# A change to a kernel

A Trainium2 kernel in raw Bass. Each change is traced through the code before it is run; then its result is given, and at the end why.

## The inputs

From the reference program:

~~~python
D_MODEL = 1024
BATCH = 1
SEQ = 256
DEPTH = 1
DEC_BATCH = 8
DEC_SEQ = 1
PAST_LEN = 2048
PAGE_SIZE = 128
BRANCH_W = D_MODEL // 2
SWA_HEAD_DIM = 64
SWA_HEADS = BRANCH_W // SWA_HEAD_DIM
SWA_KV_HEADS = 2
WINDOW = 128
SWA_BLOCK = 128
GDN_HEAD_DIM = 128
GDN_HEADS = BRANCH_W // GDN_HEAD_DIM
CONV_WIDTH = 4
GDN_CHUNK = 64
MEM_LEN = 256
MEM_HEADS = 4
MEM_HEAD_DIM = BRANCH_W // MEM_HEADS
N_BRANCH = 3
N_EXPERTS = 32
TOP_K = 4
D_FF = D_MODEL
SWIGLU_LIMIT = 7.0
SWIGLU_ALPHA = 1.702
MOE_BLOCK = 128
EPS = 1e-6
SWA_Q_W = SWA_HEADS * SWA_HEAD_DIM
SWA_KV_W = SWA_KV_HEADS * SWA_HEAD_DIM
GDN_W = GDN_HEADS * GDN_HEAD_DIM
GDN_CONV_W = 3 * GDN_W
MEM_W = MEM_HEADS * MEM_HEAD_DIM
GATE_W = N_BRANCH * D_MODEL
IN_SPLITS = (SWA_Q_W, SWA_KV_W, SWA_KV_W, GDN_W, GDN_W, GDN_W, GDN_W, GDN_HEADS, GDN_HEADS, MEM_W, GATE_W)
IN_WIDTH = sum(IN_SPLITS)
IN_OFFSETS = tuple(int(o) for o in np.cumsum(IN_SPLITS)[:-1])
kernel_name = 'hybrid_swa_gdn_mem_moe_step'
~~~

The reference program's inputs, by name, type and shape:

~~~text
x_prompt: float32 [1, 256, 1024]
x_sample: float32 [8, 1, 1024]
cache_swa_k: float32 [1, 8, 128, 2, 64]
cache_swa_v: float32 [1, 8, 128, 2, 64]
state_gdn: float32 [1, 8, 4, 128, 128]
state_conv: float32 [1, 8, 3, 1536]
cache_mem_k: float32 [1, 8, 256, 4, 128]
cache_mem_v: float32 [1, 8, 256, 4, 128]
mem_prompt: float32 [1, 256, 1024]
ln1_gain: float32 [1, 1024]
w_in: float32 [1, 1024, 6408]
q_norm_swa: float32 [1, 64]
k_norm_swa: float32 [1, 64]
swa_sinks: float32 [1, 8]
conv_w: float32 [1, 4, 1536]
a_log: float32 [1, 4]
dt_bias: float32 [1, 4]
gdn_norm: float32 [1, 128]
q_norm_mem: float32 [1, 128]
k_norm_mem: float32 [1, 128]
mem_norm: float32 [1, 1024]
w_mem_kv: float32 [1, 1024, 1024]
w_branch: float32 [1, 3, 512, 1024]
w_out: float32 [1, 1024, 1024]
ln2_gain: float32 [1, 1024]
w_router: float32 [1, 1024, 32]
b_router: float32 [1, 32]
w_mlp1: float32 [1, 32, 1024, 2048]
b_mlp1: float32 [1, 32, 2048]
w_mlp2: float32 [1, 32, 1024, 1024]
b_mlp2: float32 [1, 32, 1024]
~~~

## The kernel

This version passes the check below. Parts that the changes do not touch are left out, as marked.

~~~python
from contextlib import ExitStack
import concourse.bass as bass
from concourse import mybir
F32 = mybir.dt.float32
BF16 = mybir.dt.bfloat16
I32 = mybir.dt.int32
U32 = mybir.dt.uint32
ALU = mybir.AluOpType
ACT = mybir.ActivationFunctionType
AX = mybir.AxisListType.X
P = 128
D = 1024
KD = D // P
NP_TOK = 256
NB = 8
T = NP_TOK + NB
EPS = 1e-6
NEG = -1e30
HD_S, H_S, KV_S, WIN = 64, 8, 2, 128
HD_G, H_G = 128, 4
HD_M, H_M, MEM = 128, 4, 256
N_EXP, TOP_K = 32, 4
LIMIT, ALPHA = 7.0, 1.702
SLOTS, SLOT = 12, 2048
PRE_SLOTS = 8
BLK = 64
EXTRA = 16
N_ITEM = N_EXP + EXTRA + 2
N_BLK = -(-T // BLK)
CONV_FLAT = 3 + NP_TOK + 4 * NB
OFF_Z, OFF_AB, OFF_QM, OFF_GATE = 2304, 2816, 2824, 3336
BRANCHES = (0, 1, 2)
TOK = [(0, P), (P, P), (2 * P, NB)]
INVERSE = [
# ... lines 35 to 56 left out
INV_COPIES = sum(step[3][0] == "copy" for step in INVERSE)
def inverse_out(s, c):
    copies = sum(step[3][0] == "copy" for step in INVERSE[:s])
    if INVERSE[s][3][0] == "copy":
        return ("inv_act", copies + 1) if c else ("inv", 2 * s - copies + 1)
    return "inv", 2 * s - copies + 1 + c
CHAINS = {
# ... lines 64 to 93 left out
PRIMED = ("put", "y_evac")
def build_layer(nc, A, O):
    with ExitStack() as ctx:
        build_program(nc, ctx, A, O)
def build_program(nc, ctx, A, O):
    sems, signalled = {}, {}
    where = {name: (chain, i) for chain, steps in CHAINS.items() for i, (name, _) in enumerate(steps)}
    def handle(name):
        if name not in sems:
            sems[name] = ctx.enter_context(nc.semaphore(name))
        return sems[name]
    def sem(name):
        if name not in where:
            return handle(name)
        chain, i = where[name]
        signalled[name] = signalled.get(name, 0) + 1
        for before_it, count in CHAINS[chain][:i]:
            assert signalled.get(before_it, 0) == count, (name, before_it)
        assert signalled[name] <= CHAINS[chain][i][1], name
        return handle(chain)
    def at(name, n):
        if name not in where:
            return handle(name), n + (name in PRIMED)
        chain, i = where[name]
        return handle(chain), sum(count for _, count in CHAINS[chain][:i]) + n
    made = {}
    def link(eng, name, ins):
        made[name] = made.get(name, 0) + 1
        ins.then_inc(sem(name), 1)
        eng.wait_ge(*at(name, made[name]))
    ring = ctx.enter_context(nc.sbuf_tensor("ring", [P, SLOTS, SLOT], F32))
    ARENA = 28632
    arena = ctx.enter_context(nc.sbuf_tensor("arena", [P, ARENA], F32))
    top = [0]
    def take(n):
        top[0] += n
        assert top[0] <= ARENA, top[0]
        return arena[:, top[0] - n:top[0]]
    def cols(region, a, n):
        return region[:, a:a + n]
    def grid(v, n):
        return v.rearrange("p (k n) -> p k n", n=n)
# ... lines 136 to 170 left out
    G = grid(G_flat, T)
# ... lines 172 to 195 left out
    B = [ctx.enter_context(nc.psum_tensor(f"bank{i}", [P, 512], F32)) for i in range(8)]
    LN1, LN2, LNM, C_GDN, C_QM, C_QS, C_KS, C_CONV = 0, 8, 16, 24, 25, 26, 27, 28
    w_in, w_mkv, w_br, w_out = A["w_in"][0], A["w_mem_kv"][0], A["w_branch"][0], A["w_out"][0]
    def columns(w, a):
        return [(0, SLOT, 256, w[:, a:a + 256].rearrange("(k p) n -> p k n", p=P))]
    pieces = [columns(w_in, OFF_QM + 256 * i) for i in range(2)]
    PC_MKV = len(pieces)
    pieces += [columns(w_mkv, 256 * i) for i in range(4)]
    PC_IN = len(pieces)
    pieces += [columns(w_in, 256 * i) for i in range(OFF_Z // 256)]
    N_PROJ = len(pieces)
    PC_LATE = {}
    def late_pieces(first, end):
        for i in range(first, end):
            PC_LATE[i] = len(pieces)
            pieces.append(columns(w_in, OFF_Z + 256 * i if i < 2 else OFF_GATE + 256 * (i - 2)))
    late_pieces(0, 8)
    PC_SWA = len(pieces)
# ... lines 214 to 216 left out
    PC_STATE = len(pieces)
# ... lines 218 to 220 left out
    PC_BR = {}
    def branch_pieces(n):
        PC_BR[n] = len(pieces)
        v = w_br[n].rearrange("(c p) d -> p c d", p=P)
        return [[(0, SLOT, 512, v[:, :, 512 * i:512 * i + 512])] for i in range(2)]
    pieces += branch_pieces(BRANCHES[0])
    mk, mv = (A[name][0].rearrange("b (c m) h d -> m (b c) (h d)", m=P) for name in ("cache_mem_k", "cache_mem_v"))
    PC_MK = len(pieces)
    pieces += [[(0, SLOT, 512, mk[:, 4 * i:4 * i + 4, :])] for i in range(4)]
    pieces += branch_pieces(BRANCHES[1])
    PC_MV = len(pieces)
    pieces += [[(0, SLOT, 512, mv[:, 4 * i:4 * i + 4, :])] for i in range(4)]
    pieces += branch_pieces(BRANCHES[2])
    PC_OUT = len(pieces)
    pieces += [columns(w_out, 256 * i) for i in range(4)]
    N_PRE = len(pieces)
    ODD_FREE = [("o_ready", 1), ("ms_q", 1), ("o_ready", 1), ("ms_o_ps", 8)]
# ... lines 238 to 251 left out
    def slot(i):
        return ring[:, i % PRE_SLOTS, :]
    def has_landed(eng, i):
        eng.wait_ge(landed[i % PRE_SLOTS], landed_at[i])
    odd_landed = [sem(f"odd_landed{q}") for q in range(4)]
    odd_first_landed = sem("odd_first_landed")
    def first_slot(p):
        return (N_PRE + p) % PRE_SLOTS
    def first_landed(eng, pair, u, p):
        s = first_slot(p)
        if p == 0:
            if u:
                eng.wait_ge(odd_first_landed, (pair + 1) * 16)
            else:
                eng.wait_ge(landed[s], (pair + 1) * 16 + landed_pre[s])
        elif p % 2 == 0:
            eng.wait_ge(landed[s], (pair * 2 + (u + 1)) * 16 + landed_pre[s])
    def first_piece(u, p):
        if u and p < 2:
            return odd_first_home[:, SLOT * p:SLOT * p + SLOT]
        return ring[:, first_slot(p), :]
    def second_landed(eng, pair, u, q):
        eng.wait_ge(odd_landed[q] if u else landed[PRE_SLOTS + q], (pair + 1) * 16)
    def second_piece(u, q):
        return odd_home[q] if u else ring[:, PRE_SLOTS + q, :]
    OB = [(B[5], B[6], B[7]), (B[0], B[1], B[2])]
    LATE_BANKS = [2, 3, 0, 1, 3, 4, 5, 7, 6, 7, 6, 7, 0, 1, 6, 7, 6] + [1 + (n + 1) % 2 for n in range(17, 23)] + [7, 3, 3, 3, 3]
    n_store = [0]
    MEM_BANKS = (5, 7, 2, 3)
    HN = [4, 5, 8, 4]
    HN_BASE = [0, 4, 9, 17]
# ... lines 283 to 317 left out
    OUTER_BANKS = [4, 5, 6, 7, 0, 1, 2, 4]
# ... lines 319 to 337 left out
    xg = grid(cols(region_cv, 0, 1024), 2 * BLK)
    h_sb = cols(region_cv, 1024, 1024)
# ... lines 340 to 354 left out
    def tmp(place, n):
        used_tmp[place] += n
        return arena[:, used_tmp[place] - n:used_tmp[place]]
# ... lines 358 to 367 left out
    def moe(n):
        used_cols[0] += n
        assert used_cols[0] <= at_homes - at_mem
        return cols(region_mem, used_cols[0] - n, n)
# ... lines 372 to 379 left out
    def bc(v, n):
        return v.unsqueeze(len(v.shape)).broadcast_to([*v.shape, n])
    def mid(v, n):
        return v.unsqueeze(1).broadcast_to([v.shape[0], n, v.shape[1]])
    @block.sync
    def _(sp):
# ... lines 386 to 395 left out
        def load_first(e, u, p):
            s = first_slot(p)
            home = odd_first_home if u and p == 0 else ring[:, s:s + 2, :].rearrange("p s n -> p (s n)")
            sp.dma_start(home, w1[bass.ds(e, 1), p // 2, :, :].rearrange("e p n -> p (e n)")).then_inc(
                odd_first_landed if u and p == 0 else landed[s], 16)
        def load_second(e, u, q):
            sp.dma_start(second_piece(u, q), w2[bass.ds(e, 1), 2 * (q % 2) + q // 2, :, :].rearrange("e p n -> p (e n)")).then_inc(
                odd_landed[q] if u else landed[PRE_SLOTS + q], 16)
        def first_start(e, item, u):
            sp.wait_ge(*at("mm1", item * 8 - 16 + 2))
            load_first(e, u, 0)
        def first_rest(e, item, u):
            for p in range(2, 8, 2):
                sp.wait_ge(*at("mm1", item * 8 - 8 + (p + 2)))
                load_first(e, u, p)
        def second_matrix(e, item, u):
            for q in range(4):
                sp.wait_ge(*at("mm2", item * 4 - 8 + (q + 1)))
                load_second(e, u, q)
# ... lines 415 to 432 left out
        AHEAD = 4
# ... lines 434 to 467 left out
    def _(pool):
        def step(ins):
            link(pool, "pool_step", ins)
        step(pool.memset(arena[:, 0:3 * P], 1.0))
        step(pool.affine_select(out=ident, in_=ident, compare_op=ALU.is_equal, fill=0.0, base=0,
                                pattern=[[-1, P]], channel_multiplier=1))
        pool.nop().then_inc(sem("const_ready"), 1)
        step(pool.memset(arena[:, at_early:at_early + 3 * P], 1.0))
        step(pool.affine_select(out=tri_incl, in_=tri_incl, compare_op=ALU.is_ge, fill=0.0, base=0,
# ... lines 477 to 506 left out
        def spread(v, n):
            return v.broadcast_to([P, n])
# ... lines 509 to 515 left out
        def store(dst, src):
            pool.dma_start(dst, src).then_inc(sem("stored"), 16)
            n_store[0] += 1
# ... lines 519 to 525 left out
        pool.wait_ge(*at("stored", 16 * n_store[0]))
        pool.nop().then_inc(sem("memkv_stored"), 1)
        pool.wait_ge(*at("conv_rows_ready", 3))
        store(O["conv_p"][0, 0], cso[0:3, :])
        store(O["conv_s"][0].rearrange("b j n -> (b j) n"), cso[3:27, :])
        pool.wait_ge(*at("stored", 16 * n_store[0]))
        pool.nop().then_inc(sem("conv_stored"), 1)
        pool.wait_ge(*at("swa_rows_ready", 2))
        store(O["swa_kp"][0, 0].rearrange("w k d -> w (k d)"), kv_nat[:, 2 * P:3 * P])
# ... lines 535 to 537 left out
        pool.wait_ge(*at("stored", 16 * n_store[0]))
        pool.nop().then_inc(sem("swa_stored"), 1)
        pool.wait_ge(*at("gdn_state_ready", 1))
        store(O["gdn_p"][0, 0].rearrange("h k v -> k h v"), s_one)
# ... lines 542 to 544 left out
        pool.wait_ge(*at("stored", 16 * n_store[0]))
        pool.nop().then_inc(sem("gdn_stored"), 1)
        pool.wait_ge(*at("merged", 24))
        for g in range(4):
# ... lines 549 to 555 left out
    def _(pe):
        def mm(out, lhsT, rhs, start=True, stop=True):
            return nc.tensor.matmul(out, lhsT, rhs, start=start, stop=stop, skip_group_check=True)
        def tr(out, in_):
            n = in_.shape[0]
            return nc.tensor.transpose(out, in_, ident[0:n, 0:n])
        def stay_awake(bank, n, width=512):
            for _ in range(n):
                mm(bank[:, 0:width], ones, xT_flat[:, 0:width])
# ... lines 565 to 567 left out
        def evacuated(k):
            return at("x_evac", k) if k <= 5 else at("x_late", k - 5)
# ... lines 570 to 596 left out
        def project(i, half, n, rhs):
            if half == 0:
                has_landed(pe, i)
            if n >= 4:
                pe.wait_ge(*at("proj_evac", n - 3))
            w = grid(slot(i), 256)
            for k in range(KD):
                if n == 0:
                    pe.wait_ge(*at("hT_ready", k + 1))
                ins = mm(B[n % 4][:, 0:T], w[:, k, P * half:P * half + P], rhs[:, k, :], start=(k == 0), stop=(k == KD - 1))
            ins.then_inc(sem("proj"), 1)
        def late(n, after=None, blocks=range(KD), scores=None):
            if blocks[0] == 0:
                has_landed(pe, PC_LATE[n // 2])
# ... lines 611 to 616 left out
            for k in blocks:
                ins = mm(B[LATE_BANKS[n]][:, 0:T], w[:, k, a:a + P], hT[:, k, :], start=(k == 0), stop=(k == KD - 1))
            if blocks[-1] == KD - 1:
                ins.then_inc(sem("late_ps"), 1)
        def branch(j, chunks=range(8)):
            for d in chunks:
                i = PC_BR[BRANCHES[j]] + d // 4
                has_landed(pe, i)
                w = grid(slot(i), 512)
                m = 8 * j + d
                if m >= 4:
                    pe.wait_ge(*at("merged", m - 3))
                for c in range(4):
                    ins = mm(B[4 + m % 4][:, 0:T], w[:, c, P * (d % 4):P * (d % 4) + P], oT[:, 4 * BRANCHES[j] + c, :],
                             start=(c == 0), stop=(c == 3))
                ins.then_inc(sem("branch"), 1)
        def norm_sums(s, lhsT, squares=G_flat):
            pe.wait_ge(*at("hn_sq", s + 1))
            for i in range(HN[s]):
                if i >= 4 or s:
                    pe.wait_ge(*at("hn_rt", max(HN_BASE[s], HN_BASE[s] + i - 3) if i >= 4 else HN_BASE[s]))
                mm(B[4 + i % 4][:, 0:T], lhsT, squares[:, T * i:T * i + T]).then_inc(sem("hn_ss"), 1)
# ... lines 639 to 649 left out
        for n in range(4, 12):
# ... lines 651 to 653 left out
            w = grid(slot(i), 256)
            for k in range(KD):
                ins = mm(B[n % 4][:, 0:256], memTn[:, k, P * c:P * c + P], w[:, k, :], start=(k == 0), stop=(k == KD - 1))
            ins.then_inc(sem("proj"), 1)
        pe.wait_ge(*at("const_ready", 3))
# ... lines 659 to 664 left out
        pe.wait_ge(*at("hn_rt", 4))
        for k in range(KD):
            ins = mm(B[4][0:8, 0:T], w_ab[:, k, :], hT[:, k, :], start=(k == 0), stop=(k == KD - 1))
        ins.then_inc(sem("ab_ps"), 1)
        pe.wait_ge(*at("proj_evac", 28))
# ... lines 670 to 717 left out
        def mm_scores(i, bank):
            h, q = i // 2, i % 2
            return mm(bank[:, 0:256], qm[:, h, P * q:P * q + P], KmT[:, h, :])
        def mm_turn(i, bank):
            tr(bank[:, 0:P], mm_s[:, i, 0:P])
            return tr(bank[:, P:2 * P], mm_s[:, i, P:2 * P])
        def mm_values(i):
            h, q = i // 2, i % 2
            pe.wait_ge(*at("mm_pT", i + 1))
            if q == 0 and h >= 2:
                pe.wait_ge(*at("mm_o", h - 1))
            for c in range(2):
                ins = mm(B[4 + h % 2][:, P * q:P * q + P], Vm[:, c, P * h:P * h + P], mm_pT[:, i % 2, P * c:P * c + P],
                         start=(c == 0), stop=(c == 1))
            ins.then_inc(sem("mm_o_ps"), 1)
# ... lines 733 to 744 left out
        def sw_scores(i, bank):
            r = HD_S * (i % 2)
            q, k = qsk[r:r + HD_S, i // 2, :], k_dup[r:r + HD_S, i // 4, :]
            mm(bank[:, 0:P], q[:, 0:P], k[:, 0:P])
            return mm(bank[:, P:3 * P], q[:, P:2 * P], k[:, 0:2 * P])
        def sw_turn(i, bank):
            for c in range(3):
                ins = tr(bank[:, P * c:P * c + P], sw_s3[:, i, P * c:P * c + P])
            return ins
        def sw_values(i):
            r, v = HD_S * (i % 2), HD_S * (i // 4)
            pe.wait_ge(*at("sw_pT", i + 1))
            if i % 2 == 0 and i >= 4:
                pe.wait_ge(*at("sw_o", i // 2 - 1))
            out = B[4 + (i // 2) % 2][r:r + HD_S, :]
            mm(out[:, 0:P], kv_nat[:, v:v + HD_S], sw_pT[:, i % 2, 0:P])
            mm(out[:, P:2 * P], kv_nat[:, v:v + HD_S], sw_pT[:, i % 2, P:2 * P], stop=False)
            mm(out[:, P:2 * P], kv_nat[:, P + v:P + v + HD_S], sw_pT[:, i % 2, 2 * P:3 * P],
               start=False).then_inc(sem("sw_o_ps"), 1)
        attend("sw", 8, ((10, None, None), (11, None, None), (12, None, 7), (13, None, 8)), sw_scores, sw_values, sw_turn)
        late(14, after=10, blocks=range(0, 2))
# ... lines 766 to 787 left out
        late(16, after=14)
# ... lines 789 to 855 left out
        def per_head(bank, left, right, name, **kw):
            for h in range(H_G):
                ins = mm(bank[:, P * h:P * h + P], left(h), right(h), **kw)
            if name:
                ins.then_inc(sem(name), 1)
# ... lines 861 to 875 left out
        for h in range(H_G):
            mm(B[5][:, P * h:P * h + P], s_one[:, h, :], q_dec[:, h, :], stop=False)
            ins = mm(B[5][:, P * h:P * h + P], v_new[:, h, :], intra[:, 4 + h, :], start=False)
        ins.then_inc(sem("gd_o1"), 1)
        per_head(B[2], lambda h: k_dec[:, 4 + h, :], lambda h: v_new[:, h, :], "gd_s2")
# ... lines 881 to 898 left out
        late(25, after=24)
# ... lines 900 to 902 left out
        late(26, after=25)
# ... lines 904 to 913 left out
        late(27, after=26, blocks=range(4, 8))
# ... lines 915 to 957 left out
        def router_round(i):
            pe.wait_ge(*at("x1", 4 * i + 4))
            for k in range(4 * i, 4 * i + 4):
                g = 32 * (k % 4)
                ins = mm(B[5][g:g + 32, 0:T], w_rt[:, k, :], xT[:, k, :], start=(i == 0), stop=(i == 1))
            ins.then_inc(sem("lg_ps"), 1)
        def square_round(i):
            pe.wait_ge(*at("ln_sq", 4 * i + 6))
            for k in range(4 * i, 4 * i + 4):
                g = 32 * (k % 4)
                ins = mm(B[6][g:g + 32, 0:T], ones[:, 0:32], G[:, k, :], start=(i == 0), stop=(i == 1))
            ins.then_inc(sem("sq_ps"), 1)
        def rows_of_h2(c, j):
            a, n = TOK[c]
            pe.wait_ge(*at("gain_x", 4 * j + 4))
            for k in range(4):
                ins = tr(B[H2_BANKS[c][j]][0:n, P * k:P * k + P], hT[:, 4 * j + k, a:a + n])
            ins.then_inc(sem("h2_nat_ps"), 1)
        pe.wait_ge(*at("merged", 24))
        for d in range(8):
# ... lines 978 to 980 left out
            if d >= 4:
                pe.wait_ge(*at("x1", d - 3))
            for k in range(KD):
                ins = mm(B[d % 4][:, 0:T], w[:, k, P * (d % 2):P * (d % 2) + P], mT[:, k, :], start=(k == 0), stop=(k == KD - 1))
            ins.then_inc(sem("out_ps"), 1)
        pe.wait_ge(*at("wrt_ready", 1))
# ... lines 987 to 1005 left out
        for c, (a, n) in enumerate(TOK):
            for i in range(c):
                mm(B[5][0:n, 32 * c:32 * c + 32], ones[:, 0:n], sel_n[:, i, :], start=(i == 0), stop=False)
            ins = mm(B[5][0:n, 32 * c:32 * c + 32], tri_strict[0:n, 0:n], sel_n[0:n, c, :], start=(c == 0), stop=True)
        ins.then_inc(sem("rank"), 1)
        stay_awake(B[4], 2)
        pe.wait_ge(*at("b_landed", 64))
        pe.wait_ge(*at("h2_nat", 4))
        for J in range(2):
            for t in range(2):
                a = 256 * J + t
                ins = tr(B[3][:, P * (2 * J + t):P * (2 * J + t) + P], b1_rows[:, a:a + 255:2])
        ins.then_inc(sem("b1_ps"), 1)
        def gather_rows(u):
            pe.wait_ge(*at("pick_0", u + 1))
            for c, (a, n) in enumerate(TOK):
                for r in range(2):
                    ins = mm(B[6][64 * r:64 * r + 64, :], pick[0:n, c, BLK * u:BLK * u + BLK],
                             h2_nat[0:n, c, 512 * r:512 * r + 512], start=(c == 0), stop=(c == 2))
            ins.then_inc(sem("xn_ps"), 1)
        def turn_rows(u, bank):
            pe.wait_ge(*at("xn", u + 1))
            for k in range(4):
                ins = tr(bank[:, P * k:P * k + P], xn[:, P * k:P * k + P])
            ins.then_inc(sem("xg_ps"), 1)
        pe.wait_ge(*at("h2_nat", 6))
        gather_rows(0)
        pe.wait_ge(*at("gate_ready", 1))
        for c, (a, n) in enumerate(TOK):
            ins = tr(B[0][0:32, a:a + n], gate_n[0:n, c, :])
        ins.then_inc(sem("gateT_ps"), 1)
        turn_rows(0, B[2])
        pe.wait_ge(*at("sel_rows", 1))
        for c, (a, n) in enumerate(TOK):
            ins = mm(B[7][:, 0:1], sel4[0:n, c, :, :].rearrange("p r e -> p (r e)"), ones[0:n, 0:1], start=(c == 0), stop=(c == 2))
        ins.then_inc(sem("counts"), 1)
        H, TB, YB, SB = B[0:2], B[2:4], B[4], B[5:8]
        def first_layer(pair, u, between=None):
            for k in range(KD):
                first_landed(pe, pair, u, k)
                w = first_piece(u, k)
                for g in range(2):
                    for r in range(2):
                        a = D * g + 512 * r
                        ins = mm(H[g][64 * r:64 * r + 64, :], xg[:, k, BLK * u:BLK * u + BLK], w[:, a:a + 512],
                                 start=(k == 0), stop=(k == KD - 1))
                    if k == KD - 1 and g == 0:
                        ins.then_inc(sem("h_ps"), 1)
                ins.then_inc(sem("mm1"), 1)
                if between is not None:
                    between(k)
        def turn_hidden(pair, u):
            for half in range(2):
                for g in range(2):
                    if half == 0:
                        pe.wait_ge(*at(("h_act", "h_dve")[g], pair * 2 + (u + 1)))
                    for s in range(2):
                        a = 512 * g + 256 * half + s
                        ins = tr(TB[half][:, 256 * g + P * s:256 * g + P * s + P], h_sb[:, a:a + 255:2])
                ins.then_inc(sem("hT_ps"), 1)
        def second_layer(pair, u, js):
            for j in js:
                if j % 2 == 0:
                    pe.wait_ge(*at("act", pair * 4 + (2 * u + j // 2 + 1)))
                second_landed(pe, pair, u, j)
                w = second_piece(u, j)
                for k in range(2):
                    for r in range(2):
                        a = 256 * (j // 2) + P * k + BLK * (j % 2)
                        ins = mm(YB[64 * r:64 * r + 64, :], act_e[:, a:a + BLK],
                                 w[:, D * k + 512 * r:D * k + 512 * r + 512], start=(j == 0 and k == 0),
                                 stop=(j == 3 and k == 1))
                ins.then_inc(sem("mm2"), 1)
        def scatter(pair, ds, bias=False):
            for d in ds:
                if d >= 3:
                    pe.wait_ge(*at("acc_done", pair * 8 + (d - 2)))
                ins = mm(SB[d % 3][:, 0:T], y_e[:, P * d:P * d + P], put, stop=not bias)
                if bias:
                    ins = mm(SB[d % 3][:, 0:T], b2_rows[0:N_EXP, P * d:P * d + P], gate_T[0:N_EXP, :], start=False)
                ins.then_inc(sem("scat_ps"), 1)
        def gather_pair(half):
            for c, (a, n) in enumerate(TOK):
                ins = mm(SB[1 - half][:, :], pick[0:n, c, :], h2_nat[0:n, c, 512 * half:512 * half + 512],
                         start=(c == 0), stop=(c == 2))
            ins.then_inc(sem("xn_ps"), 1)
        def turn_pair(pair, half):
            pe.wait_ge(*at("xn", pair * 2 + (half + 3)))
            for k in range(4):
                ins = tr(SB[1 - half][:, P * k:P * k + P], xn_pair[:, 512 * half + P * k:512 * half + P * k + P])
            ins.then_inc(sem("xg_ps"), 1)
        def item_counts(k):
            if k == 1:
                pe.wait_ge(*at("more", 1))
                mm(B[7][:, 8:9], tri_strict, more_f)
                mm(B[7][0:1, 12:13], more_f, ones[:, 0:1]).then_inc(sem("more_ps"), 1)
            if k == 4:
                pe.wait_ge(*at("hot", 1))
                mm(B[7][0:1, 16:32], e_col, item_hot)
                mm(B[7][0:1, 32:48], thr_off, item_hot).then_inc(sem("hot_ps"), 1)
        def first_of_pair(pair, bias=False, early=0):
            def beside(k):
                if k == 1 and early:
                    pe.wait_ge(*at("put", pair))
                    pe.wait_ge(*at("y_evac", pair * 4))
                    scatter(pair, range(0, early), bias)
# ... lines 1112 to 1120 left out
        def second_of_pair(pair):
# ... lines 1122 to 1135 left out
            second_layer(pair, 1, range(2, 4))
        pe.nop().then_inc(sem("scat_ps"), 8)
        pe.wait_ge(*at("xg", 1))
        first_layer(0, 0, item_counts)
        gather_rows(1)
# ... lines 1141 to 1143 left out
        second_layer(0, 0, range(0, 4))
        pe.wait_ge(*at("xg", 2))
        second_of_pair(0)
        n_loop = pe.value_load(item_count[0:1, 0:1], min_val=N_EXP // 2 - 1, max_val=(N_EXP + EXTRA) // 2 - 1)
        BIAS_PAIR = 8
        with pe.Fori(1, BIAS_PAIR) as pair:
            pe.wait_ge(*at("xg", pair * 2 + 2))
            first_of_pair(pair)
            second_of_pair(pair)
        pe.wait_ge(*at("xg", BIAS_PAIR * 2 + 2))
        pe.wait_ge(*at("gateT", 1))
        pe.wait_ge(*at("b2_landed", 16))
        first_of_pair(BIAS_PAIR, bias=True)
        second_of_pair(BIAS_PAIR)
        with pe.Fori(BIAS_PAIR + 1, n_loop) as pair:
            pe.wait_ge(*at("xg", pair * 2 + 2))
            first_of_pair(pair)
            second_of_pair(pair)
        pair = n_loop
        pe.wait_ge(*at("xg", pair * 2 + 2))
        first_of_pair(pair, early=4)
        def turn_x(c, half):
            a, n = TOK[c]
            for i in range(4):
                nc.tensor.matmul(OB[half][c][0:n, P * i:P * i + P], xT[:, 4 * half + i, a:a + n], ident, start=(i == 0),
                                 stop=False, is_transpose=True, skip_group_check=True)
        def beside_first(k):
            if k == 1:
                pe.wait_ge(*at("acc_done", pair * 8 + 8))
                for c in range(3):
                    turn_x(c, 0)
                pe.wait_ge(*at("gpicks", pair + 1))
                for c, (a, n) in enumerate(TOK):
                    ins = tr(TB[1][:, a:a + n], gpick[0:n, c, :])
                ins.then_inc(sem("put_ps"), 1)
# ... lines 1179 to 1187 left out
        for half in range(2):
            pe.wait_ge(*at("y_evac" if half == 0 else "y_last", pair * 4 + 3 if half == 0 else 1))
            for c, (a, n) in enumerate(TOK):
                mm(OB[half][c][0:n, :], put[:, a:a + n], y_e[:, 512 * half:512 * half + 512], start=False).then_inc(sem("y_ps"), 1)
    @block.scalar
    def _(act):
        fn = nc.scalar.activation
        def step(ins):
            link(act, "act_step", ins)
        def norm_root(s, scale):
            for i in range(HN[s]):
                act.wait_ge(*at("hn_ss", HN_BASE[s] + i + 1))
                if i == 0 and s:
                    act.wait_ge(*at("hn_done", HN_BASE[s]))
                fn(rt[:, i, :], B[4 + i % 4][:, 0:T], ACT.Ln, bias=eps_col, scale=scale).then_inc(sem("hn_rt"), 1)
            act.wait_ge(*at("hn_rt", HN_BASE[s] + HN[s]))
            fn(rt[:, 0:HN[s], :], rt[:, 0:HN[s], :], ACT.Exp, scale=-0.5).then_inc(sem("hn_inv"), 1)
# ... lines 1205 to 1212 left out
        for half in range(2):
# ... lines 1214 to 1216 left out
        def late_to_sbuf(*chunks):
            for n in chunks:
                act.wait_ge(*at("late_ps", n + 1))
                dst = zT[:, n, :] if n < 4 else gates[:, n - 4, :]
                fn(dst, B[LATE_BANKS[n]][:, 0:T], ACT.Copy).then_inc(sem("late_out"), 1)
# ... lines 1222 to 1255 left out
        def conv_sigmoid(c):
            act.wait_ge(*at("conv_y", c + 1))
            if c >= 2:
                act.wait_ge(*at("conv_done", c - 1))
            fn(conv_sg[:, c % 2, :], conv_y[:, c % 2, :], ACT.Sigmoid).then_inc(sem("conv_sg"), 1)
# ... lines 1261 to 1287 left out
        act.wait_ge(*at("hn_ss", HN_BASE[2]))
        fn(G_flat, cv_flat[:, 0:KD * T], ACT.Square).then_inc(sem("hn_sq"), 1)
        late_to_sbuf(2, 3)
        norm_root(2, 1.0)
# ... lines 1292 to 1296 left out
        step(fn(gt1, gt1, ACT.Ln, bias=1.0))
# ... lines 1298 to 1377 left out
        def gate_sigmoids(i):
            act.wait_ge(*at("late_out", 8 * i + 12))
            own = gates_flat[:, 8 * i * T:8 * (i + 1) * T]
            fn(own, own, ACT.Sigmoid).then_inc(sem("gates"), 1)
        act.wait_ge(*at("gs_v", 1))
        fn(sq3, oT_flat[:, 4 * T:8 * T], ACT.Square).then_inc(sem("hn_sq"), 1)
# ... lines 1384 to 1395 left out
        fn(stat[:, 101:102], eps_col, ACT.Sqrt)
        for k in range(KD):
            act.wait_ge(*at("x1", k + 1))
            fn(G[:, k, :], xT[:, k, :], ACT.Square).then_inc(sem("ln_sq"), 1)
# ... lines 1400 to 1414 left out
            if c == 0:
                act.wait_ge(*at("top", 1))
                fn(top_p, top_p, ACT.Exp).then_inc(sem("top_e"), 1)
        def xg_half(i):
            return xg[:, 4 * i:4 * i + 4, :].rearrange("p k n -> p (k n)")
        def rows_evac(u):
            act.wait_ge(*at("xn_ps", u + 1))
            fn(xn, B[6][:, :], ACT.Copy).then_inc(sem("xn"), 1)
        def turned_evac(u, bank):
            act.wait_ge(*at("xg_ps", u + 1))
            fn(xg[:, :, BLK * u:BLK * u + BLK].rearrange("p (r k) n -> p r k n", r=2),
               bank[:, :].rearrange("p (k r n) -> p r k n", k=4, r=2), ACT.Copy).then_inc(sem("xg"), 1)
        rows_evac(0)
        act.wait_ge(*at("gateT_ps", 1))
        fn(gate_T[0:N_EXP, :], B[0][0:32, 0:T], ACT.Copy).then_inc(sem("gateT"), 1)
        turned_evac(0, B[2])
        act.wait_ge(*at("b1_ps", 1))
        act.wait_ge(*at("moe_ready", 1))
        for f in range(4):
            J, t = f // 2, f % 2
            ins = fn(b1_e.rearrange("p e (h g t r) -> p h t g r e", h=2, g=2, t=2)[:, J, t],
                     B[3][:, P * f:P * f + P].rearrange("p (g r e) -> p g r e", g=2, r=2), ACT.Copy)
        ins.then_inc(sem("b1_done"), 1)
        for name in ("put", "y_evac"):
            act.nop().then_inc(sem(name), 1)
        def gate_half(pair, u, half):
            act.wait_ge(*at("glu", pair * 4 + (2 * u + half + 1)))
            fn(sg[half], hid[half][:, 0:256], ACT.Sigmoid, scale=ALPHA).then_inc(sem("sg"), 1)
        def out_rows(pair, u, parts=range(2)):
            act.wait_ge(*at("mm2", pair * 8 + (4 * u + 4)))
            for r in parts:
                fn(y_e[64 * u:64 * u + 64, 512 * r:512 * r + 512], B[4][64 * r:64 * r + 64, :], ACT.Copy).then_inc(sem("y_evac"), 1)
        def glu_evac(pair, u):
            act.wait_ge(*at("h_ps", pair * 2 + (u + 1)))
            fn(h_sb[:, 0:512], B[0][:, :], ACT.Copy).then_inc(sem("h_act"), 1)
        def put_evac(pair, bank):
            act.wait_ge(*at("put_ps", pair + 1))
            fn(put, bank[:, 0:T], ACT.Copy).then_inc(sem("put"), 1)
        def first_of_pair(pair):
            fn(stat[:, 101:102], eps_col, ACT.Sigmoid)
            glu_evac(pair, 0)
            gate_half(pair, 0, 0)
            gate_half(pair, 0, 1)
            out_rows(pair, 0)
        def pair_rows_evac(pair, half):
            act.wait_ge(*at("xn_ps", pair * 2 + (half + 3)))
            fn(xn_pair[:, 512 * half:512 * half + 512], B[6 - half][:, :], ACT.Copy).then_inc(sem("xn"), 1)
        def second_of_pair(pair):
            glu_evac(pair, 1)
            pair_rows_evac(pair, 0)
            gate_half(pair, 1, 0)
            pair_rows_evac(pair, 1)
            gate_half(pair, 1, 1)
            put_evac(pair, B[7])
            for half in range(2):
                act.wait_ge(*at("xg_ps", pair * 2 + (half + 3)))
                fn(xg_half(half), B[6 - half][:, :], ACT.Copy).then_inc(sem("xg"), 1)
            out_rows(pair, 1)
        fn(stat[:, 101:102], eps_col, ACT.Sigmoid)
        glu_evac(0, 0)
        rows_evac(1)
        gate_half(0, 0, 0)
        turned_evac(1, B[7])
        gate_half(0, 0, 1)
        out_rows(0, 0)
        second_of_pair(0)
        act.wait_ge(*at("items_ready", 1))
        n_loop = act.value_load(item_count[0:1, 0:1], min_val=N_EXP // 2 - 1, max_val=(N_EXP + EXTRA) // 2 - 1)
# ... lines 1483 to 1485 left out
        pair = n_loop
# ... lines 1487 to 1492 left out
        for half in range(2):
# ... lines 1494 to 1499 left out
    def _(dve):
        v = nc.vector
        def step(ins):
            link(dve, "dve_step", ins)
        def norm_scale(s, dst, gains):
            dve.wait_ge(*at("hn_inv", s + 1))
            for i in range(HN[s]):
                v.scalar_tensor_tensor(dst(i), dst(i), gains(i), rt[:, i, :], ALU.mult, ALU.mult).then_inc(sem("hn_done"), 1)
        def column(i):
            return colp[:, i:i + 1]
# ... lines 1510 to 1512 left out
        for r in range(4):
            v.memset(thr_col[32 * r:32 * r + 32, :], float(BLK * (r + 1)))
        for k in range(KD):
            dve.wait_ge(*at("x_T", k + 1))
            v.tensor_copy(xT[:, k, :], B[k % 4][:, 0:T]).then_inc(sem("x_evac" if k < 5 else "x_late"), 1)
# ... lines 1518 to 1524 left out
        dve.wait_ge(*at("rs_b", 1))
        for k in range(KD):
            v.scalar_tensor_tensor(hT[:, k, :], xT[:, k, :], column(LN1 + k), B[4][:, 0:T], ALU.mult,
                                   ALU.mult).then_inc(sem("hT_ready"), 1)
# ... lines 1529 to 1531 left out
        dve.wait_ge(*at("rsm_ready", 1))
        for k in range(KD):
            dve.wait_ge(*at("mem_T", k // 2 + 1))
            a = NP_TOK * (k % 2)
# ... lines 1536 to 1538 left out
        step(v.scalar_tensor_tensor(e_col, thr_col, -0.5, e_col, ALU.mult, ALU.add))
        v.tensor_scalar(thr_off, thr_col, float(-BLK * N_BLK), None, ALU.add)
        step(v.tensor_scalar(e_col, e_col, 32.0, None, ALU.add))
        for g in range(4):
# ... lines 1543 to 1720 left out
        for s, (kind, a, b, what) in enumerate(INVERSE):
            for c in range(1 if what[0] == "copy" else 2):
                dve.wait_ge(*at("inv_ps", 2 * s + c + 1))
                bank = B[(5, 6, 7, 0)[2 * (s % 2) + c]]
                own = slice(512 * c, 512 * c + 512)
                ps = bank[:, :]
                if what[0] == "parts":
                    g4 = slice(4 * c, 4 * c + 4)
                    step(v.tensor_tensor(inv[1][:, g4, :], grid(ps, P), mid(diag16, 4), ALU.mult))
                    step(v.tensor_tensor(inv_flat[2][:, own], ps, inv_flat[1][:, own], ALU.subtract))
                    step(v.tensor_tensor(inv[3][:, g4, :], mid(ident, 4), inv[1][:, g4, :], ALU.subtract))
                    ins = v.tensor_tensor(inv[0][:, g4, :], inv[0][:, g4, :], mid(diag16, 4), ALU.mult)
                elif what[0] == "copy":
                    ins = v.tensor_copy(inv_flat[what[1]][:, own], ps)
                elif what[0] == "add":
                    ins = v.tensor_tensor(inv_flat[what[1]][:, own], inv_flat[what[1]][:, own], ps, ALU.add)
                else:
                    ins = v.tensor_tensor(inv_flat[what[1]][:, own], inv_flat[what[1]][:, own], ps, ALU.subtract)
                ins.then_inc(sem("inv"), 1)
        dve.wait_ge(*at("gd_s1", 1))
# ... lines 1741 to 1756 left out
        def by_bh(u):
            return u.rearrange("p h b -> p b h")
# ... lines 1759 to 1802 left out
        def merge(j, chunks=range(8)):
            n = BRANCHES[j]
            for d in chunks:
                dve.wait_ge(*at("branch", 8 * j + d + 1))
                ps = B[4 + d % 4][:, 0:T]
                if j == 0:
                    v.tensor_tensor(mT[:, d, :], ps, gates[:, 8 * n + d, :], ALU.mult).then_inc(sem("merged"), 1)
                else:
                    step(v.tensor_tensor(mtmp[:, d % 2, :], ps, gates[:, 8 * n + d, :], ALU.mult))
                    v.tensor_tensor(mT[:, d, :], mT[:, d, :], mtmp[:, d % 2, :], ALU.add).then_inc(sem("merged"), 1)
# ... lines 1813 to 1889 left out
        v.tensor_reduce(gate_n, hot4.rearrange("p c k e -> p c e k"), AX, ALU.add).then_inc(sem("gate_ready"), 1)
        dve.wait_ge(*at("rank", 1))
        v.scalar_tensor_tensor(pos_n[:, 0:2, :], grid(B[5][:, 0:64], 32), 1.0, sel_n[:, 0:2, :], ALU.add, ALU.mult)
        step(v.scalar_tensor_tensor(pos_n[0:NB, 2, :], B[5][0:NB, 64:96], 1.0, sel_n[0:NB, 2, :], ALU.add, ALU.mult))
        v.tensor_scalar(pos_n[:, 0:2, :], pos_n[:, 0:2, :], -1.0, None, ALU.add)
        step(v.tensor_scalar(pos_n[0:NB, 2, :], pos_n[0:NB, 2, :], -1.0, None, ALU.add))
        for u in range(2):
            for c, (a, n) in enumerate(TOK):
                ins = v.tensor_scalar(pick[0:n, c, BLK * u:BLK * u + BLK], places[0:n, 0:BLK], pos_n[0:n, c, u:u + 1], None,
                                      ALU.is_equal)
            ins.then_inc(sem("pick_0"), 1)
        v.tensor_copy(sel4, sel_n.unsqueeze(2).broadcast_to([P, 3, 4, 32])).then_inc(sem("sel_rows"), 1)
        dve.wait_ge(*at("counts", 1))
        v.tensor_tensor(more_f, B[7][:, 0:1], thr_col, ALU.is_gt).then_inc(sem("more"), 1)
        dve.wait_ge(*at("more_ps", 1))
        v.tensor_copy(more_pos, B[7][:, 8:9])
        step(v.tensor_copy(item_f[0:1, 8:9], B[7][0:1, 12:13]))
        v.tensor_scalar(item_hot, iota32[:, 0:16], more_pos, more_f, ALU.is_equal, ALU.mult).then_inc(sem("hot"), 1)
        step(v.tensor_scalar(item_f[0:1, 0:8], iota32[0:1, 0:16:2], item_f[0:1, 8:9], None, ALU.is_lt))
        step(v.tensor_reduce(item_f[0:1, 9:10], item_f[0:1, 0:8], AX, ALU.add))
        v.tensor_scalar(item_count[0:1, :], item_f[0:1, 9:10], float(N_EXP // 2 - 1), None, ALU.add)
        v.tensor_copy(item_expert[0:1, 0:N_EXP], iota32[0:1, :])
        dve.wait_ge(*at("hot_ps", 1))
        v.tensor_copy(item_expert[0:1, N_EXP:N_EXP + EXTRA], B[7][0:1, 16:32])
        step(v.tensor_scalar(item_first[0:1, N_EXP:N_EXP + EXTRA], B[7][0:1, 32:48], float(BLK * N_BLK), None, ALU.add))
        dve.nop().then_inc(sem("items_ready"), 1)
        dve.wait_ge(*at("b1_done", 1))
        E_STEPS = 12
        def expert_of(i):
            return dve.value_load(item_expert[0:1, bass.ds(i, 1)], min_val=0, max_val=N_EXP - 1)
        def first_of(i):
            return dve.value_load(item_first[0:1, bass.ds(i, 1)], min_val=0, max_val=BLK * N_BLK)
        def lin_evac(pair, u):
            dve.wait_ge(*at("mm1", pair * 16 + (8 * u + 8)))
            v.tensor_copy(h_sb[:, 512:1024], B[1][:, :]).then_inc(sem("h_dve"), 1)
        def accumulate(pair, ds):
            for d in ds:
                dve.wait_ge(*at("scat_ps", pair * 8 + (d + 1)))
                v.tensor_tensor(xT[:, d, :], xT[:, d, :], B[5 + d % 3][:, 0:T], ALU.add).then_inc(sem("acc_done"), 1)
        def activate(pair, u, half, b1):
            n = 2 * u + half
            t = hid[half]
            own = b1[:, 8 * half:8 * half + 8]
            dve.wait_ge(*at("hT_ps", pair * 4 + (n + 1)))
            v.tensor_tensor(grid(t, BLK), grid(B[2 + half][:, :], BLK), bc(own, BLK), ALU.add).then_inc(sem("e_step"), 1)
            dve.wait_ge(*at("e_step", pair * E_STEPS + (3 * n + 1)))
            v.tensor_scalar(t[:, 0:256], t[:, 0:256], LIMIT, None, ALU.min).then_inc(sem("glu"), 1)
            v.tensor_scalar(t[:, 256:512], t[:, 256:512], LIMIT, -LIMIT, ALU.min, ALU.max).then_inc(sem("e_step"), 1)
            dve.wait_ge(*at("glu", pair * 4 + (n + 1)))
            dve.wait_ge(*at("e_step", pair * E_STEPS + (3 * n + 2)))
            v.scalar_tensor_tensor(t[:, 256:512], t[:, 256:512], 1.0, t[:, 0:256], ALU.add, ALU.mult).then_inc(sem("e_step"), 1)
            dve.wait_ge(*at("e_step", pair * E_STEPS + (3 * n + 3)))
            dve.wait_ge(*at("sg", pair * 4 + (n + 1)))
            v.tensor_tensor(act_e[:, 256 * half:256 * half + 256], t[:, 256:512], sg[half], ALU.mult).then_inc(sem("act"), 1)
        def b1_of(e):
            if isinstance(e, int):
                return b1_e[:, e, :]
            return b1_e[:, bass.ds(e, 1), :].rearrange("p i f -> p (i f)")
        def block_of(first):
            return places[:, 0:BLK] if first is None else places[:, bass.ds(first, BLK)]
        def expert_col(t, n, c, e):
            return t[0:n, c, e:e + 1] if isinstance(e, int) else t[0:n, c, bass.ds(e, 1)]
        def first_expert(pair, e, early=False):
            if early:
                accumulate(pair, range(0, 4))
            lin_evac(pair, 0)
            if not early:
                accumulate(pair, range(0, 4))
            activate(pair, 0, 0, b1_of(e))
            accumulate(pair, range(4, 6))
            activate(pair, 0, 1, b1_of(e))
            accumulate(pair, range(6, 8))
        def gated_picks(own):
            for u, (e, first) in enumerate(own):
                for c, (a, n) in enumerate(TOK):
                    ins = v.tensor_scalar(gpick[0:n, c, BLK * u:BLK * u + BLK], block_of(first)[0:n, :],
                                          expert_col(pos_n, n, c, e), expert_col(gate_n, n, c, e), ALU.is_equal, ALU.mult)
            ins.then_inc(sem("gpicks"), 1)
        def next_picks(u, e, first):
            for c, (a, n) in enumerate(TOK):
                ins = v.tensor_scalar(pick[0:n, c, BLK * u:BLK * u + BLK], block_of(first)[0:n, :],
                                      expert_col(pos_n, n, c, e), None, ALU.is_equal)
            return ins
        dve.nop().then_inc(sem("acc_done"), 8)
        lin_evac(0, 0)
        activate(0, 0, 0, b1_of(0))
# ... lines 1976 to 1994 left out
        pair = n_loop
        own_e = [expert_of(pair * 2 + u) for u in range(2)]
        first_expert(pair, own_e[0], early=True)
# ... lines 1998 to 2003 left out
        for half in range(2):
# ... lines 2005 to 2009 left out
_INS = ['x_prompt', 'x_sample', 'cache_swa_k', 'cache_swa_v', 'state_gdn', 'state_conv', 'cache_mem_k', 'cache_mem_v',
# ... lines 2011 to 2013 left out
_OUTS = [('y_p', (1, 256, 1024)), ('y_s', (8, 1, 1024)), ('swa_kp', (1, 1, 128, 2, 64)), ('swa_vp', (1, 1, 128, 2, 64)),
# ... lines 2015 to 2017 left out
def kernel(**inputs):
# ... lines 2019 to 2021 left out
    from concourse.bass_utils import run_bass_kernel_spmd as _run
    nc = _bacc.Bacc("TRN2", target_bir_lowering=False, num_devices=1)
    arrays, A, O = {}, {}, {}
    for name in _INS:
        a = _np.ascontiguousarray(inputs[name])
        arrays[f"in_{name}"] = a
        A[name] = nc.dram_tensor(f"in_{name}", a.shape, _mybir.dt.from_np(a.dtype), kind="ExternalInput").ap()
    for name, shape in _OUTS:
        O[name] = nc.dram_tensor(f"out_{name}", shape, _mybir.dt.float32, kind="ExternalOutput").ap()
# ... lines 2031 to 2034 left out
~~~

## The check

Each version is built for the chip and then run in the instruction-level simulator with its race detector on. The run must end, and the outputs must be finite and agree with the reference within bounds. A version can fail by a data race, a semaphore race, a deadlock, NaN or inf, wrong values, a read of memory that it has not written, or a refusal by the build. The simulator fills memory that was never written with NaN and refuses most reads of bytes that still belong to an earlier tile.

## Change 1, to the kernel above

~~~diff
--- before.py
+++ after.py
@@ -1040,27 +1040,31 @@
             ins = mm(B[7][:, 0:1], sel4[0:n, c, :, :].rearrange("p r e -> p (r e)"), ones[0:n, 0:1], start=(c == 0), stop=(c == 2))
         ins.then_inc(sem("counts"), 1)
         H, TB, YB, SB = B[0:2], B[2:4], B[4], B[5:8]
+        def first_part(u, k, half):
+            w = grid(first_piece(u, k), D)
+            for r in range(2):
+                a = 512 * r + 256 * half
+                ins = mm(H[half][64 * r:64 * r + 64, :], xg[:, k, BLK * u:BLK * u + BLK], w[:, :, a:a + 256],
+                         start=(k == 0), stop=(k == KD - 1))
+            return ins
         def first_layer(pair, u, between=None):
-            for k in range(KD):
+            for k in range(KD - 2):
                 first_landed(pe, pair, u, k)
-                w = first_piece(u, k)
-                for g in range(2):
-                    for r in range(2):
-                        a = D * g + 512 * r
-                        ins = mm(H[g][64 * r:64 * r + 64, :], xg[:, k, BLK * u:BLK * u + BLK], w[:, a:a + 512],
-                                 start=(k == 0), stop=(k == KD - 1))
-                    if k == KD - 1 and g == 0:
-                        ins.then_inc(sem("h_ps"), 1)
-                ins.then_inc(sem("mm1"), 1)
+                first_part(u, k, 0)
+                first_part(u, k, 1).then_inc(sem("mm1"), 1)
                 if between is not None:
                     between(k)
+            first_landed(pe, pair, u, KD - 2)
+            first_part(u, KD - 2, 0)
+            first_part(u, KD - 1, 0).then_inc(sem("h_ps"), 1)
+            first_part(u, KD - 2, 1)
+            first_part(u, KD - 1, 1).then_inc(sem("mm1"), 2)
         def turn_hidden(pair, u):
             for half in range(2):
+                pe.wait_ge(*at(("h_act", "h_dve")[half], pair * 2 + (u + 1)))
                 for g in range(2):
-                    if half == 0:
-                        pe.wait_ge(*at(("h_act", "h_dve")[g], pair * 2 + (u + 1)))
                     for s in range(2):
-                        a = 512 * g + 256 * half + s
+                        a = 512 * half + 256 * g + s
                         ins = tr(TB[half][:, 256 * g + P * s:256 * g + P * s + P], h_sb[:, a:a + 255:2])
                 ins.then_inc(sem("hT_ps"), 1)
         def second_layer(pair, u, js):
~~~

### Trace

1. Hunks, in order.
 - New `first_part(u, k, half)`: two matmuls into `H[half]` (bank 0 or 1), with rhs `w[:, :, a:a + 256]`, where `w` is the piece viewed as [128, 2, 1024].
 - `first_layer`: the loop now covers k = 0..5. Pieces 6 and 7 are then run bank by bank, `h_ps` rises by 1, `mm1` by 2 at the end, and `between` is called for k = 0..5 only.
 - `turn_hidden`: the wait moves to one per half, `h_act` for half 0 and `h_dve` for half 1. The column base becomes `512 * half + 256 * g + s`.

2. Operands of `first_part`. `first_piece` gives 2048 columns, from `ring[:, first_slot(p), :]` or from `odd_first_home[:, SLOT * p:SLOT * p + SLOT]`. `grid(v, n)` gives [128, 2, 1024].
 - For r=0, half=0: columns 0..255 of both g. For r=1, half=1: a=768, columns 768..1023, the end of each block. No overrun.
 - The rhs is 2 x 256 = 512 elements per partition with steps 1024 and 1; the output is 512 fp32, one bank exactly. The partition comes from dim 0 only. The Trainium skill's PSUM page limits one matmul output to one bank, and this meets it.
 - Could the 3-D moving operand against a 2-D output be refused? Element counts agree and no printed line demands equal rank. A small builder risk remains.

3. Accumulation flags. Bank `half`, rows 0..63 get k=0 with start, then k=1..7 without; rows 64..127 likewise. Each start covers two whole quadrants, and one matmul writes all 512 columns of them. Could the r=1 start clear bits for r=0? The Trainium skill's PSUM page makes the cleared region the bank times the quadrants written, so rows 0..63 are untouched. For each half the order over k is 0,...,5,6,7, and stop falls at k=7.

4. Values. Old bank g, row block r, column j held output column 1024g + 512r + j. New bank `half` holds at column 256g + j the output column 1024g + 512r + 256half + j.
 - `glu_evac` still copies bank 0 to `h_sb[:, 0:512]`, and `lin_evac` copies bank 1 to `h_sb[:, 512:1024]`. So `h_sb[.., 512half + 256g + j]` is the wanted element.
 - Transpose half=0, g=1, s=0: a=256, reads 256..510 step 2, which is g=1, columns 512r + 0,2,.. Before, a=512 in the old layout named the same elements.
 - half=1, g=1, s=1: a=769 through 1023. Inside the tile.
 - The destination `TB[half][:, 256g + 128s ...]` is unchanged, so `activate` sees the same contents, and `b1_e` and the limits still match.

5. `mm1` counts. Six increments of 1 plus one of 2 give 8 per item, as before. `first_rest` for p=2 needs item*8-8+4, reached once k=3 of the previous item is finished; p=4 needs +6, after k=5; p=6 needs +8. Does +6 promise pieces 4 and 5? Both parts of k=5 precede the sixth increment, and MATMULs complete in program order. `first_start` needs +2 two items back, after k=1. `lin_evac` needs +8, at the final bank 1 matmul. The skipped value 7 has no printed waiter. An increment larger than 1 already occurs on `pe.nop().then_inc(sem("scat_ps"), 8)`. Balanced.

6. Landing waits. `first_landed` waits only for even p, because `load_first` brings two pieces at once. The loop handles p=0,2,4; `first_landed(pe, pair, u, KD - 2)` is p=6 and covers 7 too. All reads of 6 and 7 follow it.

7. `between`. Printed callbacks act at k=1 and k=4 in `item_counts`, at k=1 in `beside`, and at k=1 in `beside_first`. Some lines of `first_of_pair`, `second_of_pair` and the closing stage are left out, so a callback at k=6 or 7 cannot be excluded or assumed; no printed one is lost.

8. `h_ps`. It now rides on k=7 of bank 0, after rows 0..63 and 64..127 of that piece in PE order. ACT then reads bank 0 while PE writes bank 1. Different banks, no collision.

9. The weakened wait. Half 0 used to wait for `h_act` before its g=0 transposes into bank 2 and for `h_dve` before its g=1 ones; now only for `h_act`. `h_dve` also followed the earlier `activate` in DVE order, whose `v.tensor_tensor(grid(t, BLK), grid(B[2 + half][:, :], BLK), ...)` reads bank 2. Can PE overwrite bank 2 too early?
 - On ACT, `glu_evac(pair, 1)` stands after `gate_half(pair, 0, 0)` and `gate_half(pair, 0, 1)`. Each of those waits on `glu`.
 - DVE raises `glu` only after `dve.wait_ge(*at("e_step", pair * E_STEPS + (3 * n + 1)))`, which is satisfied when the bank read has completed.
 - Across pairs, `second_of_pair` runs both `gate_half(pair, 1, ...)` before the next `glu_evac`. For example `glu` 4 precedes pair 1's first `h_act`.
 So `h_act` carries the bank 2 and bank 3 reads of the previous item. Closed without `h_dve`.

10. First item. Bank 2 was last filled by `turn_rows(0, B[2])`; ACT reads it in `turned_evac`, and PE waits `xg` 1 before `first_layer(0, 0, ...)`. Bank 3 held the `b1` transposes; half 1 waits `h_dve`, and DVE passed `b1_done` before `lin_evac`. Nothing is exposed.

11. `h_sb`. Half 0 reads columns 0..511, all written by ACT; DVE may be writing 512..1023 then, disjoint bytes. Half 1 has passed both waits. Overwriting for the next item: `glu_evac` needs the next `h_ps` and `lin_evac` the next `mm1`, both on matmuls that the printed dependencies place behind the transposes. Reuse of banks 0 and 1 still follows both waits, since half 1 completes the pair.

12. Deadlock. Half 0 waits for less than before; half 1 needs `h_dve`, fed by `mm1` issued earlier on PE. In the last pair, `first_expert(..., early=True)` accumulates before `lin_evac`; its four scatters stay at k=1, still called. No new cycle.

13. Weighing. The layout is permuted consistently on the write and read sides, and counts stay whole. The riskiest new access is the half 0, g=1 transpose into bank 2 without `h_dve`, closed by `act.wait_ge(*at("glu", ...))` ahead of the next `glu_evac`. Residual doubts are the 3-D moving operand and the unseen callbacks. The forecast is a pass.

Verdict before the run: it passes the check (chance of passing: 84 in 100).

### Result

The version passed the check. It also gave the right result on a Trainium2 chip.

## Why change 1 passed

A near version failed with a data race:

~~~text
PsumBankConflict: PSUM bank conflict (core 0): DVE READ(bank1) and the earlier PE WRITE(bank1) both use PSUM bank 1, partitions 0-31, and nothing orders them: the earlier instruction is PE instruction #1359 and engine DVE is only synchronized with PE instructions through #1352.
Prior Instruction I-2534 :  PE Matmult out=[dt.float32@bank1_set+256:[[512, 64], [1, 256]]] in=[dt.float32@ring_set+3328:[[24576, 128], [1, 256]], dt.float32@arena_set+9454:[[28632, 128], [1, 64]]] start_tensor_calc=False stop_tensor_calc=True tile_size=(128, 64) tile_position=(0, 0) 
[cut]
~~~

From that version to this one:

~~~diff
--- before.py
+++ after.py
@@ -1041,34 +1041,29 @@
         ins.then_inc(sem("counts"), 1)
         H, TB, YB, SB = B[0:2], B[2:4], B[4], B[5:8]
+        def first_part(u, k, half):
+            w = grid(first_piece(u, k), D)
+            for r in range(2):
+                a = 512 * r + 256 * half
+                ins = mm(H[half][64 * r:64 * r + 64, :], xg[:, k, BLK * u:BLK * u + BLK], w[:, :, a:a + 256],
+                         start=(k == 0), stop=(k == KD - 1))
+            return ins
         def first_layer(pair, u, between=None):
             for k in range(KD - 2):
                 first_landed(pe, pair, u, k)
-                w = first_piece(u, k)
-                for g in range(2):
-                    for r in range(2):
-                        a = D * g + 512 * r
-                        ins = mm(H[g][64 * r:64 * r + 64, :], xg[:, k, BLK * u:BLK * u + BLK], w[:, a:a + 512],
-                                 start=(k == 0), stop=False)
-                ins.then_inc(sem("mm1"), 1)
+                first_part(u, k, 0)
+                first_part(u, k, 1).then_inc(sem("mm1"), 1)
                 if between is not None:
                     between(k)
             first_landed(pe, pair, u, KD - 2)
-            for half in range(2):
-                for k in range(KD - 2, KD):
-                    w = first_piece(u, k)
-                    for g in range(2):
-                        for r in range(2):
-                            a = D * g + 512 * r + 256 * half
-                            ins = mm(H[g][64 * r:64 * r + 64, 256 * half:256 * half + 256],
-                                     xg[:, k, BLK * u:BLK * u + BLK], w[:, a:a + 256], start=False, stop=(k == KD - 1))
-                ins.then_inc(sem("h_half"), 1)
-            pe.wait_ge(*at("h_half", pair * 4 + (2 * u + 2)))
-            pe.nop().then_inc(sem("mm1"), 2)
+            first_part(u, KD - 2, 0)
+            first_part(u, KD - 1, 0).then_inc(sem("h_ps"), 1)
+            first_part(u, KD - 2, 1)
+            first_part(u, KD - 1, 1).then_inc(sem("mm1"), 2)
         def turn_hidden(pair, u):
             for half in range(2):
+                pe.wait_ge(*at(("h_act", "h_dve")[half], pair * 2 + (u + 1)))
                 for g in range(2):
-                    pe.wait_ge(*at(("h_act", "h_dve")[g], pair * 4 + (2 * u + half + 1)))
                     for s in range(2):
-                        a = 512 * g + 256 * half + s
+                        a = 512 * half + 256 * g + s
                         ins = tr(TB[half][:, 256 * g + P * s:256 * g + P * s + P], h_sb[:, a:a + 255:2])
                 ins.then_inc(sem("hT_ps"), 1)
@@ -1455,8 +1450,6 @@
                 fn(y_e[64 * u:64 * u + 64, 512 * r:512 * r + 512], B[4][64 * r:64 * r + 64, :], ACT.Copy).then_inc(sem("y_evac"), 1)
         def glu_evac(pair, u):
-            for half in range(2):
-                act.wait_ge(*at("h_half", pair * 4 + (2 * u + half + 1)))
-                own = slice(256 * half, 256 * half + 256)
-                fn(h_sb[:, own], B[0][:, own], ACT.Copy).then_inc(sem("h_act"), 1)
+            act.wait_ge(*at("h_ps", pair * 2 + (u + 1)))
+            fn(h_sb[:, 0:512], B[0][:, :], ACT.Copy).then_inc(sem("h_act"), 1)
         def put_evac(pair, bank):
             act.wait_ge(*at("put_ps", pair + 1))
@@ -1932,8 +1925,6 @@
             return dve.value_load(item_first[0:1, bass.ds(i, 1)], min_val=0, max_val=BLK * N_BLK)
         def lin_evac(pair, u):
-            for half in range(2):
-                dve.wait_ge(*at("h_half", pair * 4 + (2 * u + half + 1)))
-                a = 256 * half
-                v.tensor_copy(h_sb[:, 512 + a:768 + a], B[1][:, a:a + 256]).then_inc(sem("h_dve"), 1)
+            dve.wait_ge(*at("mm1", pair * 16 + (8 * u + 8)))
+            v.tensor_copy(h_sb[:, 512:1024], B[1][:, :]).then_inc(sem("h_dve"), 1)
         def accumulate(pair, ds):
             for d in ds:
~~~

The place most easily broken is the hand-over of banks 0 and 1 while PE is still issuing the last two pieces. `first_part` gives each bank one column half of both g, so a bank is finished as a whole. `first_part(u, KD - 1, 0).then_inc(sem("h_ps"), 1)` is the last write to bank 0, and PE then writes only bank 1. `lin_evac` waits for `mm1` at `pair * 16 + (8 * u + 8)`, which the last bank 1 matmul raises by 2.

The near version split each bank by columns and raised `h_half` after the first half. DVE then copied `B[1][:, a:a + 256]` while PE wrote the other 256 columns of that bank.

The message fits exactly. Output `bank1_set+256`, start False and stop True is half 1, k = 7, g = 1. Its ring offset 3328 is 2048 + 1280, giving a = 1280 and r = 0. Counting from 1352, the last half 0 matmul, four for k = 6 and three for k = 7 reach 1359.

The rule comes from the message and the Trainium skill's PSUM page: two engines must be ordered per bank and quadrant, even on disjoint columns.

The trace in hindsight. The forecast was right. Step 8 decided it, with step 5's `mm1` count: each bank is read only after its last matmul, and PE writes bank 1 while ACT reads bank 0. Step 11's "the printed dependencies place behind the transposes" rests on left-out lines, since no call of `turn_hidden` is printed; so does step 12's issue order on PE. For the first item of a pair, printed waits on `hT_ps` and `glu` also protect `h_sb`. Step 9 spoke of all pairs although ACT's loop and nearly all of its last pair are left out. The pass settles the build's acceptance of the 3-D moving operand and, for the tested run, the unseen callbacks; the correct chip run supports both.

To carry over. When an evacuation is started earlier by splitting a matmul's output, check that the split follows PSUM banks or 32-partition quadrants rather than columns within one, and that each reader's semaphore is raised by the last matmul into the bank and quadrants it reads, or by a later matmul.
